# A change to a kernel

A Trainium2 kernel in Tile. Each change is traced through the code before it is run; then its result is given, and at the end why.

## The inputs

From the reference program:

~~~python
D_MODEL = 1024
BATCH = 1
SEQ = 512
DEPTH = 2
HEAD_DIM = 64
ROT_DIM = HEAD_DIM // 4
ROPE_THETA = 500000.0
EPS = 1e-6
Q_BLOCK = 128
A_HEADS = 4
IDX_HEADS = 8
IDX_DIM = 64
INDEX_TOPK = 256
B_HEADS = 4
MOBA_BLOCK = 256
MOBA_TOPK = 3
MOBA_Q_CHUNK = 16
C_HEADS = 4
C_VDIM = 2 * HEAD_DIM
D_FF = 2816
WIDTH_A = A_HEADS * HEAD_DIM
WIDTH_B = B_HEADS * HEAD_DIM
WIDTH_C = C_HEADS * C_VDIM
MIX_WIDTH = WIDTH_A + WIDTH_B + WIDTH_C
IN_SPLITS = (A_HEADS * HEAD_DIM, HEAD_DIM, HEAD_DIM, IDX_HEADS * IDX_DIM, IDX_DIM, IDX_HEADS,
             B_HEADS * HEAD_DIM, B_HEADS * HEAD_DIM, B_HEADS * HEAD_DIM,
             C_HEADS * 2 * HEAD_DIM, C_HEADS * 2 * HEAD_DIM, C_HEADS * C_VDIM,
             D_MODEL, D_MODEL, D_MODEL)
IN_WIDTH = sum(IN_SPLITS)
kernel_name = 'hybrid_dsa_moba_diffattn_macaron'
_drawn_inputs = setup_inputs
def setup_inputs(seed: int = 0) -> dict:
    key = jax.random.key(seed)
    ks = jax.random.split(key, 14)
    x = jax.random.normal(ks[0], (BATCH, SEQ, D_MODEL), jnp.float32)
    offset = jax.random.randint(ks[1], (BATCH, 1), 0, 4096, dtype=jnp.int32)
    positions = (offset + jnp.arange(SEQ, dtype=jnp.int32)[None, :]).astype(jnp.int32)
    norm_g = 1.0 + 0.02 * jax.random.normal(ks[2], (DEPTH, 3, D_MODEL), jnp.float32)
    w_in = jax.random.normal(ks[3], (DEPTH, D_MODEL, IN_WIDTH), jnp.float32) * D_MODEL ** -0.5
    qk_norm_g = 1.0 + 0.02 * jax.random.normal(ks[4], (DEPTH, 6, HEAD_DIM), jnp.float32)
    lambda_params = 0.1 * jax.random.normal(ks[5], (DEPTH, 4, HEAD_DIM), jnp.float32)
    diff_subln_g = 1.0 + 0.02 * jax.random.normal(ks[6], (DEPTH, C_VDIM), jnp.float32)
    w_branch = jnp.concatenate([
        jax.random.normal(ks[7], (DEPTH, WIDTH_A, D_MODEL), jnp.float32) * WIDTH_A ** -0.5,
        jax.random.normal(ks[8], (DEPTH, WIDTH_B, D_MODEL), jnp.float32) * WIDTH_B ** -0.5,
        jax.random.normal(ks[9], (DEPTH, WIDTH_C, D_MODEL), jnp.float32) * WIDTH_C ** -0.5], axis=1)
    w_out = jax.random.normal(ks[10], (DEPTH, D_MODEL, D_MODEL), jnp.float32) * D_MODEL ** -0.5
    ffn_w_gate = jax.random.normal(ks[11], (DEPTH, 2, D_MODEL, D_FF), jnp.float32) * D_MODEL ** -0.5
    ffn_w_up = jax.random.normal(ks[12], (DEPTH, 2, D_MODEL, D_FF), jnp.float32) * D_MODEL ** -0.5
    ffn_w_down = jax.random.normal(ks[13], (DEPTH, 2, D_FF, D_MODEL), jnp.float32) * D_FF ** -0.5
    return {'x': x, 'positions': positions, 'norm_g': norm_g, 'w_in': w_in, 'qk_norm_g': qk_norm_g,
            'lambda_params': lambda_params, 'diff_subln_g': diff_subln_g, 'w_branch': w_branch,
            'w_out': w_out, 'ffn_w_gate': ffn_w_gate, 'ffn_w_up': ffn_w_up, 'ffn_w_down': ffn_w_down}
def setup_inputs(seed=0):
    import zlib
    import numpy as np
    out = dict(_drawn_inputs(seed))
    spreads = {}
    factors = {'qk_norm_g': 3.599, 'diff_subln_g': 4.379}
    for name, (base, spread) in spreads.items():
        noise = np.random.default_rng([zlib.crc32(name.encode()), seed]).standard_normal(out[name].shape)
        drawn = base * np.exp(spread * noise) if base else spread * noise
        out[name] = __import__('jax').numpy.asarray(drawn.astype(out[name].dtype))
    for name, factor in factors.items():
        out[name] = (out[name] * factor).astype(out[name].dtype)
    return out
~~~

## The kernel

This version passes the check below. Parts that the changes do not touch are left out, as marked.

~~~python
import itertools
import math
from collections import deque
from contextlib import ExitStack, contextmanager, nullcontext
import numpy as np
import concourse.bass as bass
import concourse.tile as tile
from concourse import mybir
from concourse.masks import make_identity
from concourse._compat import with_exitstack
F32 = mybir.dt.float32
F32R = mybir.dt.float32r
BF16 = mybir.dt.bfloat16
I32 = mybir.dt.int32
AF = mybir.ActivationFunctionType
ALU = mybir.AluOpType
AX = mybir.AxisListType
P = 128
T = 512
NT = T // P
D = 1024
KD = D // P
DFF = 2816
NF = DFF // P
DEPTH = 2
HD = 64
EPS = 1e-6
TOPK = 128
NEG = -1e30
TAKEN = -3e38
WCOLS = 1024
SLOTS = 52
# ... lines 33 to 35 left out
PT = 3
ST = 2
RAW = 4
QL = 4
HL = 4
BANKS = {"mm": 2, "sc": 3, "tr": 3}
WARM = 9
RATE = 1
PICKS = 0.36
LAG_I, LAG_N = 4, 7
LAG_S, LAG_H = 4, 3
LAG_T, LAG_C, LAG_V = 3, 5, 2
AHEAD = 4
FF_PARTS = [4, 4, 4, 4, 6]
PLAIN = 4
H2 = T // 2
Q4 = KD // 2
INV_FREQ = [float.fromhex(h) for h in (
    "0x1.0000000000000p+0", "0x1.8d275e0000000p-3", "0x1.3411900000000p-5", "0x1.ddee9c0000000p-8",
    "0x1.72ba440000000p-10", "0x1.1f91f00000000p-12", "0x1.be21880000000p-15", "0x1.5a0f4e0000000p-17")]
_SPLITS = [256, 64, 64, 512, 64, 8, 256, 256, 256, 512, 512, 512, 1024, 1024, 1024]
_OFF = np.cumsum([0] + _SPLITS)
QA, KA, VA, QI, KI, WI, QB, KB, VB, QC, KC, VC, GA, GB, GC = [
    np.arange(_OFF[i], _OFF[i + 1]) for i in range(15)]
GROUPS = {
# ... lines 61 to 69 left out
def trunk_kernel(ctx, tc, xt_in, pos_in, ng_in, wgu, wdn, wgrp, wgate, wbr_s, wbr_c, wo, qkg_in, lam_in, subg_in, out):
    nc = tc.nc
    V, S, G, PE = nc.vector, nc.scalar, nc.gpsimd, nc.tensor
    const = ctx.enter_context(tc.tile_pool(name="const", bufs=1))
    big = ctx.enter_context(tc.tile_pool(name="big", bufs=1))
    wp = ctx.enter_context(tc.tile_pool(name="wp", bufs=1))
    tmp = ctx.enter_context(tc.tile_pool(name="tmp", bufs=2))
    phase = []
    sm = ctx.enter_context(tc.tile_pool(name="sm", bufs=3))
    ps = ctx.enter_context(tc.tile_pool(name="ps", bufs=1, space=bass.MemoryType.PSUM))
    dram = ctx.enter_context(tc.tile_pool(name="dram", bufs=1, space=bass.MemoryType.DRAM))
    _n = [0]
    def nm(s):
        _n[0] += 1
        return f"{s}_{_n[0]}"
    def bank(tag="mm"):
        return ps.tile([P, 512], F32, tag=tag, name=nm(tag), bufs=BANKS[tag])
    def slot(dt=F32, tag="h", cols=512):
        return big.tile([P, cols], dt, tag=tag, name=nm(tag), bufs=SLOTS)
    def temp(tag, dt=F32, cols=512, bufs=2):
        return (phase[-1] if tag in ("p0", "p1", "pt", "e", "u") else tmp).tile([P, cols], dt, tag=tag, name=nm(tag), bufs=bufs)
    zeros = tmp.tile([P, T], BF16, name="zeros", tag="t2", bufs=2)
    V.memset(zeros, 0.0)
    idle = bank("tr")
    for _ in range(WARM):
        PE.matmul(idle, zeros[:, :P], zeros, start=True, stop=True)
    ident = const.tile([P, P], F32, name="ident")
    make_identity(nc, ident)
    ident_r = const.tile([P, P], F32R, name="ident_r")
    V.tensor_copy(ident_r, ident)
    one = const.tile([P, 1], F32, name="one")
    V.memset(one, 1.0)
    ones = const.tile([P, P], F32R, name="ones")
    V.tensor_copy(ones, one.to_broadcast([P, P]))
    mean_col = const.tile([P, 1], F32, name="mean_col")
    V.memset(mean_col, 1.0 / D)
    neghalf = const.tile([P, 16], F32, name="neghalf")
    V.memset(neghalf, -0.5)
    causal = const.tile([P, 512], BF16, name="causal")
# ... lines 109 to 111 left out
    ng = const.tile([P, DEPTH * 3 * KD], F32, name="ng")
    nc.scalar.dma_start(ng, ng_in)
    qkg = const.tile([P, DEPTH * 6, HD], F32, name="qkg")
    subg = const.tile([P, DEPTH], F32, name="subg")
    x = [slot() for _ in range(KD)]
    warm = const.tile([P, 1], F32, name="warm")
    S.activation(warm, mean_col, AF.Silu)
    lam_init = [0.8 - 0.6 * math.exp(-0.3 * l) for l in range(DEPTH)]
    neg_lam = const.tile([P, DEPTH], F32, name="neg_lam")
    rc = const.tile([P, NT, 16], F32, name="rc")
    rs = const.tile([P, NT, 16], F32, name="rs")
    def tables_loads():
        lp = phase[-1].tile([P, DEPTH, 4, HD], F32, name="lp", tag="e", bufs=2)
        posi = const.tile([P, NT], I32, name="posi")
        nc.scalar.dma_start(qkg, bass.AP(tensor=qkg_in.tensor, offset=qkg_in.offset,
                                         ap=[[0, P], [1, DEPTH * 6 * HD]]))
        nc.scalar.dma_start(lp, bass.AP(tensor=lam_in.tensor, offset=lam_in.offset,
                                        ap=[[0, P], [1, DEPTH * 4 * HD]]))
        nc.scalar.dma_start(posi, pos_in)
        nc.scalar.dma_start(subg, subg_in)
        return lp, posi
    def tables(lp, posi):
        V.tensor_scalar(qkg[:, 0::2, :], qkg[:, 0::2, :], HD ** -0.5, None, op0=ALU.mult)
        lprod = tmp.tile([P, DEPTH, 2, HD], F32, name="lprod", tag="t1", bufs=T1)
        for l in range(DEPTH):
            V.tensor_tensor(lprod[:, l], lp[:, l, 0::2, :], lp[:, l, 1::2, :], op=ALU.mult)
        lsum = const.tile([P, DEPTH, 2], F32, name="lsum")
        V.reduce_sum(lsum, lprod, axis=AX.X)
        lexp = const.tile([P, DEPTH, 2], F32, name="lexp")
        S.activation(lexp, lsum, AF.Exp)
        for l in range(DEPTH):
            V.tensor_tensor(neg_lam[:, l:l + 1], lexp[:, l, 1:2], lexp[:, l, 0:1], op=ALU.subtract)
            V.tensor_scalar(neg_lam[:, l:l + 1], neg_lam[:, l:l + 1], -lam_init[l], None, op0=ALU.add)
        posf = const.tile([P, NT, 1], F32, name="posf")
        V.tensor_copy(posf.rearrange("p t o -> p (t o)"), posi)
        invf = const.tile([P, 1, 8], F32, name="invf")
        for i, f in enumerate(INV_FREQ):
            V.memset(invf[:, :, i:i + 1], f)
        ang = const.tile([P, NT, 8], F32, name="ang")
        kk = const.tile([P, NT, 8], F32, name="kk")
        V.tensor_tensor(ang, posf.to_broadcast([P, NT, 8]), invf.to_broadcast([P, NT, 8]), op=ALU.mult)
        magic = 12582912.0
        V.tensor_scalar(kk, ang, 1.0 / (2 * math.pi), magic, op0=ALU.mult, op1=ALU.add)
        V.tensor_scalar(kk, kk, -magic, None, op0=ALU.add)
        c1, c2 = 25 / 4, 17 / 512
        c3 = round((2 * math.pi - c1 - c2) * 2 ** 23) / 2 ** 23
        for c in (c1, c2, c3, 2 * math.pi - c1 - c2 - c3):
            V.scalar_tensor_tensor(ang, kk, -c, ang, op0=ALU.mult, op1=ALU.add)
        V.tensor_scalar(ang, ang, 3.1415925, -3.1415925, op0=ALU.min, op1=ALU.max)
        S.activation(rs[:, :, 8:], ang, AF.Sin)
        V.scalar_tensor_tensor(kk, ang, -1.0, ang, op0=ALU.mult, op1=ALU.max)
        V.tensor_scalar(kk, kk, -1.0, math.pi / 2, op0=ALU.mult, op1=ALU.add)
        S.activation(rc[:, :, :8], kk, AF.Sin)
        V.tensor_copy(rc[:, :, 8:], rc[:, :, :8])
        V.tensor_scalar(rs[:, :, :8], rs[:, :, 8:], -1.0, None, op0=ALU.mult)
    @contextmanager
    def behind(ins):
        traced = nc.cur_bb.bb.instructions
        start = len(traced)
        yield
        for i in nc.cur_bb.bb.instructions[start:]:
            tc.add_manual_dep(i, ins.name,
                              mybir.DependencyInfo(mybir.DependencyClass.NoSync, mybir.DependencyReason.DATA),
                              reason="behind")
    def load_w(src, cols, pieces=1):
        raw = wp.tile([P, WCOLS], F32, tag="raw", name=nm("raw"), bufs=RAW)
        hi = wp.tile([P, WCOLS], F32R, tag="hi", name=nm("hi"), bufs=HL)
        lo = wp.tile([P, WCOLS], F32R, tag="lo", name=nm("lo"), bufs=HL)
        for i in range(pieces):
            sl = slice(i * cols // pieces, (i + 1) * cols // pieces)
            nc.sync.dma_start(raw[:, sl], src[:, sl])
            S.activation(hi[:, sl], raw[:, sl], AF.Copy)
            V.tensor_tensor(lo[:, sl], raw[:, sl], hi[:, sl].bitcast(F32), op=ALU.subtract)
        return hi, lo
    def mm3(o, ah, al, bh, bl, first, last, onto=False):
        PE.matmul(o, ah, bl, start=first, stop=False, skip_group_check=onto)
        PE.matmul(o, ah, bh, start=False, stop=False, skip_group_check=onto)
        last_mm[0] = PE.matmul(o, al, bh, start=False, stop=last, skip_group_check=onto)
        return last_mm[0]
    last_mm = [None]
    class Norm:
        def __init__(self, idx):
            self.idx = idx
            self.h, self.l = {}, {}
            self.ops = {j: [] for j in range(1, 8)}
            self.acc = temp("acc", bufs=1)
            self.squared = 0
            self.stages = [self.mean_square, self.broadcast]
            self.tag = "tr" if idx % 3 == 1 else "mm"
        def gain(self, c):
            return ng[:, self.idx * KD + c:self.idx * KD + c + 1]
        def fold(self, i):
            L, R = slice(0, H2), slice(H2, T)
# ... lines 205 to 223 left out
            for j, pair, sl in ((1, b11, slice(0, H2)), (2, odd, L), (3, odd, R), (5, (ah, al), L), (7, (ah, al), R),
                                (6, (bh, bl), L), (4, (bh, bl), R)):
                self.ops[j].append(tuple(t[:, sl] for t in pair))
        def chunk(self, c, xc, squares=True):
            h, l = slot(F32R), slot(F32R)
            S.activation(h, xc, AF.Copy, scale=self.gain(c))
            V.scalar_tensor_tensor(l, xc, self.gain(c), h.bitcast(F32), op0=ALU.mult, op1=ALU.subtract)
            self.h[c], self.l[c] = h, l
            if squares:
                self.square(xc)
        def square(self, xc):
            if self.squared == 0:
                S.activation(self.acc, xc, AF.Square)
            else:
                sq = temp("t0")
                S.activation(sq, xc, AF.Square)
                V.tensor_tensor(self.acc, self.acc, sq, op=ALU.add)
            self.squared += 1
        def advance(self, mm):
            if self.stages:
                with behind(mm.ins):
                    stage = self.stages.pop(0)
                    stage()
                    if stage == self.mean_square:
                        self.diagonals()
        def mean_square(self):
            p = bank(self.tag)
            for t in range(NT):
                PE.matmul(p[:, t:t + 1], self.acc[:, t * P:(t + 1) * P], mean_col, start=True, stop=True)
            ms = sm.tile([P, NT], F32, name=nm("ms"), tag="ms")
            V.tensor_scalar(ms, p[:, :NT], EPS, None, op0=ALU.add)
            self.rn = sm.tile([P, NT, 1], F32, name=nm("rn"), tag="rn")
            G.tensor_tensor(self.rn.rearrange("p t o -> p (t o)"), ms, neghalf[:, :NT], op=ALU.pow)
        def diagonals(self):
            parts = sm.tile([P, 2, NT, 1], F32R, name=nm("rnp"), tag="rnp", bufs=1)
            V.tensor_copy(parts[:, 0], self.rn)
            V.tensor_tensor(parts[:, 1], self.rn, parts[:, 0].bitcast(F32), op=ALU.subtract)
            self.dg = [tmp.tile([P, T], F32R, tag=tag, name=nm("dg"), bufs=b) for tag, b in (("t1", T1), ("t2", 2))]
            for e, dg in enumerate(self.dg):
                V.tensor_tensor(dg.rearrange("p (t q) -> p t q", t=NT), ident_r[:, None, :].bitcast(F32).to_broadcast([P, NT, P]),
                                parts[:, e].bitcast(F32).to_broadcast([P, NT, P]), op=ALU.mult)
        def broadcast(self):
            pb = bank(self.tag)
            for e, dg in enumerate(self.dg):
                PE.matmul(pb, ones, dg, start=e == 0, stop=e == 1)
            self.rb = temp("rb", bufs=1)
            S.activation(self.rb, pb, AF.Copy)
    class Split:
        def __init__(self, tiles, src):
            self.tiles, self.src = tiles, src
            self.h = self.l = None
        def hi(self):
            self.h, self.l = self.tiles()
            S.activation(self.h, self.src, AF.Copy)
        def lo(self):
            V.tensor_tensor(self.l, self.src, self.h.bitcast(F32), op=ALU.subtract)
        def at(self, i):
            sl = slice(i * P, (i + 1) * P)
            return self.h[:, sl], self.l[:, sl]
    @contextmanager
    def in_order():
        traced = nc.cur_bb.bb.instructions
        start = len(traced)
        yield
        last = {}
        for i in traced[start:]:
            if i.engine in last:
                tc.add_manual_dep(i, last[i.engine].name,
                                  mybir.DependencyInfo(mybir.DependencyClass.NoSync, mybir.DependencyReason.DATA),
                                  reason="in order")
            last[i.engine] = i
    def raw_w():
        return wp.tile([P, WCOLS], F32, tag="raw", name=nm("raw"), bufs=RAW)
    def wide(cols=WCOLS):
        return lambda: tuple(wp.tile([P, WCOLS], F32R, tag=t, name=nm(t), bufs=HL)[:, :cols] for t in ("hi", "lo"))
    def quarter():
        return tuple(phase[-1].tile([P, 512], F32R, tag=t, name=nm(t), bufs=QL) for t in ("qhi", "qlo"))
    def hidden():
        return slot(F32R), slot(F32R)
    L, R = slice(0, H2), slice(H2, T)
    class Plain:
        def __init__(self, n, src, pieces=1):
            self.n = n
            raws = [raw_w(), raw_w()]
            self.g, self.u = (Split(wide(), r) for r in raws)
            for p in range(pieces):
                sl = slice((pieces - 1 - p) * WCOLS // pieces, (pieces - p) * WCOLS // pieces)
                for j, r in enumerate(raws):
                    nc.sync.dma_start(r[:, sl], src[:, j * WCOLS + sl.start:j * WCOLS + sl.stop])
            self.early, self.mid, self.defer, self.rest = [self.g], [], [self.u], []
        def sums(self):
            pass
        def mm(self, to, w, k, order):
            return mm3(to, *w.at(k // 2 + (0 if k % 2 else Q4)), self.n.h[k], self.n.l[k], k == order[0], k == order[-1])
        def banks(self):
            self.pg, self.pu = bank("tr"), bank("sc")
        def parts(self, to, w):
            def part(j):
                for k in (2 * j, 2 * j + 1):
                    self.mm(to, w, k, range(KD))
            return [lambda j=j: part(j) for j in range(4)]
        def first(self):
            self.banks()
            return self.parts(self.pg, self.g)
        def second(self):
            return self.parts(self.pu, self.u)
        def left(self): pass
        def right(self): pass
        def early_u(self): pass
        def late_u(self): pass
        def scaled(self):
            self.e = temp("t0")
            V.tensor_tensor(self.e, self.pg, self.n.rb, op=ALU.mult)
        def silu(self):
            self.s = temp("t1", bufs=T1)
            S.activation(self.s, self.e, AF.Silu)
        def half(self):
            V.tensor_tensor(self.s, self.s, self.n.rb, op=ALU.mult)
            self.hf = temp("t2")
        def done(self):
            V.tensor_tensor(self.hf, self.pu, self.s, op=ALU.mult)
            self.out = Split(hidden, self.hf)
    class Folded(Plain):
        def __init__(self, n, src):
            self.n = n
            ph = phase[-1]
            self.r0 = raw_w()
            self.sa = ph.tile([P, WCOLS], F32, tag="sa", name=nm("sa"), bufs=2)
            a22 = ph.tile([P, 512], F32, tag="a22", name=nm("a22"), bufs=2)
            nc.sync.dma_start(self.sa, src[:, 512:1536])
            nc.sync.dma_start(self.r0, src[:, :WCOLS])
            nc.sync.dma_start(a22, src[:, 1024:1536])
            for j in (1, 0):
                G.dma_start(self.sa[:, j * 512:(j + 1) * 512], src[:, 1536:], accum_op=ALU.add)
            self.a1, self.a22 = Split(wide(), self.r0), Split(quarter, a22)
            self.s31 = Split(wide(), self.sa)
        def sums(self):
            sb = phase[-1].tile([P, WCOLS], F32, tag="sb", name=nm("sb"), bufs=1)
            V.tensor_tensor(sb[:, :512], self.r0[:, 512:], self.sa[:, 512:], op=ALU.add)
            V.tensor_tensor(sb[:, 512:], self.r0[:, :512], sb[:, :512], op=ALU.add)
            self.s2, self.s4 = Split(quarter, sb[:, :512]), Split(quarter, sb[:, 512:])
            self.early, self.mid, self.defer, self.rest = [self.a1], [self.s2], [self.s31, self.s4], [self.a22]
        def product(self, j, to, first):
            w, at = {1: (self.a1, 4), 2: (self.a1, 0), 3: (self.s4, 0), 4: (self.a22, 0), 5: (self.s31, 4),
                     6: (self.s2, 0), 7: (self.s31, 0)}[j]
            for i in range(Q4):
                mm3(to, *w.at(at + i), *self.n.ops[j][i], first and i == 0, i == Q4 - 1, not first)
        def first(self):
            self.q, self.o = bank("sc"), bank("tr")
            ql, o = self.q[:, L], self.o
            return [lambda: self.product(1, ql, True), lambda: self.product(2, o[:, L], True), lambda: self.product(6, ql, False)]
        def second(self):
            ql, o = self.q[:, L], self.o
            return [lambda: self.product(5, o[:, R], True), lambda: self.product(7, ql, False),
                    lambda: self.product(3, o[:, R], False), lambda: self.product(4, ql, False)]
        def left(self):
            self.e = phase[-1].tile([P, T], F32, tag="e", name=nm("e"), bufs=2)
            S.activation(self.e[:, L], self.q[:, L], AF.Copy)
        def right(self):
            S.activation(self.e[:, R], self.q[:, L], AF.Copy)
        def early_u(self):
            self.up = phase[-1].tile([P, H2], F32, tag="u", name=nm("u"), bufs=2)
            S.activation(self.up, self.o[:, R], AF.Copy)
        def late_u(self):
            V.tensor_tensor(self.up, self.q[:, L], self.up, op=ALU.add)
        def scaled(self):
            V.tensor_tensor(self.e, self.e, self.o, op=ALU.add)
            V.tensor_tensor(self.e, self.e, self.n.rb, op=ALU.mult)
        def half(self):
            V.scalar_tensor_tensor(self.s, self.s, -1.0, self.n.rb, op0=ALU.mult, op1=ALU.mult)
            self.hf = temp("t2")
            V.tensor_tensor(self.hf[:, R], self.up, self.s[:, R], op=ALU.mult)
        def done(self):
            V.tensor_tensor(self.hf[:, L], self.q[:, L], self.s[:, L], op=ALU.mult)
            self.out = Split(hidden, self.hf)
    def x_from(src, c):
        nc.sync.dma_start(x[c], src[:, c, :])
        return x[c]
    def ffn(l, half, n, nxt, aside=None, x_src=None):
        with in_order():
            ffn_steps(l, half, n, nxt, aside, x_src)
    def ffn_steps(l, half, n, nxt, aside, x_src):
        ends = np.cumsum(FF_PARTS).tolist()
        starts = [0] + ends[:-1]
        cold = x_src is not None
        chunks = {}
        def load(i):
            if i < NF and i not in chunks:
                chunks[i] = (Plain(n, wgu[l, half, i], 2 if cold and i == 0 else 1) if i < PLAIN
                             else Folded(n, wgu[l, half, i]))
        def down_w(p, ds):
            cols = FF_PARTS[p] * P
            r = raw_w()
            for j, d in enumerate(ds):
                nc.sync.dma_start(r[:, j * cols:(j + 1) * cols], wdn[l, half, d, :, starts[p] * P:ends[p] * P])
            return Split(wide(cols * len(ds)), r[:, :cols * len(ds)])
        def down(o, w, at, p, ks):
            for k in ks:
                c = chunks[starts[p] + k].out
                mm3(o, *w.at(at * FF_PARTS[p] + k), c.h, c.l, k == 0, k == FF_PARTS[p] - 1)
        def residual(o, d):
            V.scalar_tensor_tensor(x[d], o, 0.5, x[d], op0=ALU.mult, op1=ALU.add)
        plan = {starts[p + 1] + 1 + t: (p, (2 * t, 2 * t + 1)) for p in range(len(FF_PARTS) - 1) for t in range(4)}
        downs = {}
        def load_down(i):
            if i in plan:
                downs[i] = down_w(*plan[i])
        pairs = deque(range(Q4))
        known = 1 if cold else 0
        if cold:
            n.chunk(0, x_from(x_src, 0), False)
            load(0)
            for c in (2, 4, 6, 1, 3, 5, 7):
                x_from(x_src, c)
            load(1)
            a = chunks[0]
            for half_, cs in ((slice(512, 1024), (2, 4, 6)), (slice(0, 512), (1, 3, 5, 7))):
                for w in (a.g, a.u):
                    if w.h is None:
                        w.h, w.l = w.tiles()
                    S.activation(w.h[:, half_], w.src[:, half_], AF.Copy)
                    V.tensor_tensor(w.l[:, half_], w.src[:, half_], w.h[:, half_].bitcast(F32), op=ALU.subtract)
                for c in cs:
                    n.chunk(c, x[c], False)
            a.banks()
            order = (0, 2, 4, 6, 1, 3, 5, 7)
            for k in order:
                a.mm(a.pg, a.g, k, order)
                a.mm(a.pu, a.u, k, order)
            chunks[1].g.hi()
            chunks[1].g.lo()
            load(2)
        else:
            load(0)
            load(1)
            chunks[0].g.hi()
            chunks[0].g.lo()
        pending = []
        for i in range(1 if cold else 0, NF + 1):
            a, b, c = chunks.get(i), chunks.get(i - 1), chunks.get(i + 1)
            load(i + 2)
            load_down(i + 1)
            fa = deque(a.first()) if a else deque()
            sb = deque(b.second()) if b and not (cold and i == 1) else deque()
            dn = plan.get(i)
            if i == NF:
                ws = [down_w(len(FF_PARTS) - 1, (d,)) for d in range(2)]
                ws[0].hi()
                ws[0].lo()
                o_tail = bank()
                fa = deque([lambda j=j: down(o_tail, ws[0], 0, len(FF_PARTS) - 1, (2 * j, 2 * j + 1)) for j in range(2)])
            def pe(units):
                if units:
                    units.popleft()()
            def act(chunk, stage):
                if chunk:
                    getattr(chunk, stage)()
            ready = [chunks[j] for j in range(i) if i > known and not hasattr(chunks[j], "s")] if i > known else []
            if a:
                for w in a.defer[:1]:
                    w.hi()
            for o, d in pending:
                residual(o, d)
            pending = []
            if cold and i == 1:
                for k in range(KD):
                    n.square(x[k])
            pe(fa)
            act(a, "left")
            if a:
                for w in a.defer[:1]:
                    w.lo()
                for w in a.defer[1:]:
                    w.hi()
            if i == known + 1:
                n.diagonals()
            pe(sb)
            act(b, "early_u")
            if a:
                for w in a.defer[1:]:
                    w.lo()
            if c:
                c.sums()
            pe(fa)
            if c:
                for w in c.early:
                    w.hi()
                for w in c.early:
                    w.lo()
            pe(sb)
            act(b, "late_u")
            pe(fa)
            act(a, "right")
            for _ in range(2 * (i > 1) if cold else 1):
                if pairs:
                    n.fold(pairs.popleft())
            if a:
                for w in a.rest:
                    w.hi()
            if i == known + 1:
                n.stages.pop(0)()
            pe(sb)
            for r in ready:
                r.scaled()
                if r is not b:
                    r.silu()
                    r.half()
                    r.done()
                    r.out.hi()
                    r.out.lo()
            if i + 1 in downs:
                downs[i + 1].hi()
            if a:
                for w in a.rest:
                    w.lo()
            if b in ready:
                b.silu()
            if i + 1 in downs:
                downs[i + 1].lo()
            os_ = []
            if dn:
                p, ds = dn
                o = bank()
                down(o, downs[i], 0, p, range(FF_PARTS[p]))
                residual(o, ds[0])
            if c:
                for w in c.mid:
                    w.hi()
            if b in ready:
                b.half()
            while fa or sb:
                pe(sb)
                pe(fa)
            if i == known:
                n.stages.pop(0)()
            if b in ready:
                b.done()
                b.out.hi()
            if dn:
                o = bank()
                down(o, downs[i], 1, p, range(FF_PARTS[p]))
                pending.append((o, ds[1]))
            if c:
                for w in c.mid:
                    w.lo()
            if b in ready:
                b.out.lo()
            if cold and i == 2:
                held = tables_loads()
            if cold and i == 3:
                tables(*held)
        p = len(FF_PARTS) - 1
        for d in range(KD):
            if d + 2 < KD:
                ws.append(down_w(p, (d + 2,)))
            if d:
                ws[d].hi()
                ws[d].lo()
            o = bank() if d else o_tail
            down(o, ws[d], 0, p, range(0 if d else 4, FF_PARTS[p]))
            residual(o, d)
            if nxt is None:
                nc.sync.dma_start(out[:, d, :], x[d])
            else:
                nxt.chunk(d, x[d])
            if aside is not None:
                nc.sync.dma_start(aside[:, d, :], x[d])
    def mixer(l, n, nxt, aside):
        goff = {}
        o_ = 0
        for name, cols in GROUPS.items():
            goff[name] = o_
            o_ += KD * len(cols)
        def per_tile(cols):
            n_ = 512 // cols
            tiles = [slot() for _ in range(NT // n_)]
            return lambda t: tiles[t // n_][:, (t % n_) * cols:(t % n_ + 1) * cols]
        def project(name):
            w_cols = len(GROUPS[name])
            kk_ = 2
            ws = []
            for k in range(0, KD, kk_):
                ws.append(load_w(wgrp[l, :, goff[name] + k * w_cols:goff[name] + (k + kk_) * w_cols], kk_ * w_cols))
            for t in range(NT):
                o = bank()
                for k in range(KD):
                    wh, wl = ws[k // kk_]
                    sl = slice((k % kk_) * w_cols, (k % kk_ + 1) * w_cols)
                    xh, xl = n.h[k][:, t * P:(t + 1) * P], n.l[k][:, t * P:(t + 1) * P]
                    PE.matmul(o[:, :w_cols], xl, wh[:, sl], start=k == 0, stop=False)
                    PE.matmul(o[:, :w_cols], xh, wh[:, sl], start=False, stop=False)
                    last_dense[0] = PE.matmul(o[:, :w_cols], xh, wl[:, sl], start=False, stop=k == KD - 1)
                    if k % 2 and k < KD - 1:
                        yield t, None
                yield t, o
        def rope(v, t, nh):
            a = sm.tile([P, 8, 16], F32, name=nm("ra"), tag="ra", bufs=2)
            b = sm.tile([P, 8, 16], F32, name=nm("rb_"), tag="rb_", bufs=2)
            ct = rc[:, t:t + 1, :].to_broadcast([P, nh, 16])
            G.tensor_tensor(a[:, :nh], v[:, :, :16], ct, op=ALU.mult)
            s0 = rs[:, t:t + 1, :8].to_broadcast([P, nh, 8])
            s1 = rs[:, t:t + 1, 8:].to_broadcast([P, nh, 8])
            G.tensor_tensor(b[:, :nh, :8], v[:, :, 8:16], s0, op=ALU.mult)
            G.tensor_tensor(b[:, :nh, 8:], v[:, :, :8], s1, op=ALU.mult)
            G.tensor_tensor(v[:, :, :16], a[:, :nh], b[:, :nh], op=ALU.add)
        def normed(o, t, spec):
# ... lines 630 to 634 left out
            ss = sm.tile([P, 8, 1], F32, name=nm("ss"), tag="ss")
# ... lines 636 to 638 left out
            def scaled():
                V.tensor_tensor(v[:, :nh], v[:, :nh], ss[:, :nh].to_broadcast([P, nh, HD]), op=ALU.mult)
                h0 = 0
                for row, hn in spec:
                    G.tensor_tensor(v[:, h0:h0 + hn], v[:, h0:h0 + hn],
                                    qkg[:, row:row + 1, :].to_broadcast([P, hn, HD]), op=ALU.mult)
                    h0 += hn
                rope(v[:, :nh], t, nh)
# ... lines 647 to 650 left out
        def defer(steps, fn):
            late.append([steps, fn])
        def tick():
            for e in late:
                e[0] -= 1
            due = [e for e in late if e[0] <= 0]
            late[:] = [e for e in late if e[0] > 0]
            with behind(last_dense[0].ins):
                for _, fn in due:
                    fn()
        def to_heads(v, nh, t, dst, lag, done):
            s = phase[-1].tile([P, 8, 2, HD], F32R, tag="st", name=nm("st"), bufs=ST)
            def split():
                S.activation(s[:, :nh, 0, :], v[:, :nh], AF.Copy)
                V.tensor_tensor(s[:, :nh, 1, :], v[:, :nh], s[:, :nh, 0, :].bitcast(F32), op=ALU.subtract)
                defer(LAG_H, turn)
            def turn():
                ps_ = [bank("tr") for _ in range(0, nh, 4)]
                for h in range(nh):
                    PE.transpose(ps_[h // 4][:, h % 4 * P:(h % 4 + 1) * P].bitcast(F32R),
                                 s[:, h].rearrange("p a d -> p (a d)"), ident_r)
                for h in sorted(range(nh), key=lambda h: (h % 4, h)):
                    nc.any.tensor_copy(dst[h][:, t * P:(t + 1) * P], ps_[h // 4][:, h % 4 * P:(h % 4 + 1) * P])
                done[0] += 1
            defer(lag, split)
        def swapped(src):
            d = slot(F32R)
            nc.sync.dma_start(d[:HD, :].bitcast(F32), src[HD:, :].bitcast(F32))
            nc.sync.dma_start(d[HD:, :].bitcast(F32), src[:HD, :].bitcast(F32))
            return d
        def scores(q, k1, k2, i):
            o = bank("sc")[:, :(i + 1) * P]
            ql = q[:, i * P:(i + 1) * P]
            PE.matmul(o, ql, k2[:, :(i + 1) * P], start=True, stop=False)
            PE.matmul(o, ql, k1[:, :(i + 1) * P], start=False, stop=True)
            return o
        def softmax_parts(q, k1, k2, i, mask, tag):
            o = scores(q, k1, k2, i)
            w = (i + 1) * P
            mx = sm.tile([P, 1], F32, name=nm("mx"), tag="mx", bufs=4)
            pr = temp(tag, bufs={"p0": P0, "p1": P1}[tag])
            V.tensor_tensor_reduce(out=pr[:, :w], in0=o, in1=mask, scale=-1.0, scalar=-TAKEN,
                                   op0=ALU.add, op1=ALU.min, accum_out=mx)
            den = sm.tile([P, 1], F32, name=nm("den"), tag="den", bufs=4)
            S.activation(pr[:, :w], pr[:, :w], AF.Exp, scale=-1.0, bias=mx, accum_out=den)
            return pr, den
        def turned(pr, i, then, lag):
            w = (i + 1) * P
            def turn():
                p = bank("tr")
                for j in range(i + 1):
                    PE.transpose(p[:, j * P:(j + 1) * P], pr[:, j * P:(j + 1) * P], ident)
                pt = temp("pt", bufs=PT)
                nc.any.tensor_copy(pt[:, :w], p[:, :w])
                then(pt)
            defer(lag, turn)
        def weighted(pr, i, v, then, lag):
            def values(pt):
                o = bank("tr")[:, :P]
                for j in range(i + 1):
                    PE.matmul(o, pt[:, j * P:(j + 1) * P], v(j), start=j == 0, stop=j == i)
                then(o)
            turned(pr, i, lambda pt: defer(LAG_V, lambda: values(pt)), lag)
        def weighted_pair(prs, i, vs, then, lag):
            pts = []
            def values():
                o = bank("tr")[:, :P]
                for j in range(i + 1):
                    for e in range(2):
                        PE.matmul(o[e * HD:(e + 1) * HD], vs[e](j), pts[e][:, j * P:(j + 1) * P], start=j == 0, stop=j == i)
                then(o)
            def collect(pt):
                pts.append(pt)
                if len(pts) == 2:
                    defer(LAG_V, values)
            for pr in prs:
# ... lines 727 to 731 left out
        wi = sm.tile([P, NT, 8], F32, name=nm("wi"), tag="wi", bufs=1)
        va = phase[-1].tile([P, NT, HD], F32, tag="va", name=nm("va"), bufs=1)
        def dense_qi():
            for t, o in project("qi"):
                if o is None:
                    yield True
                    continue
                n.advance(last_dense[0])
                v = temp("t1", bufs=T1).rearrange("p (h d) -> p h d", d=HD)
                S.activation(v, o.rearrange("p (h d) -> p h d", d=HD), AF.Copy, scale=n.rn[:, t, :])
                rope(v, t, 8)
                to_heads(v, 8, t, qis, LAG_I, ready["i"])
                yield True
        def dense_ki():
            for t, o in project("ki"):
                if o is None:
                    yield True
                    continue
                v = temp("t1", bufs=T1).rearrange("p (h d) -> p h d", d=HD)
                S.activation(v[:, 0], o[:, :HD], AF.Copy, scale=n.rn[:, t, :])
                rope(v[:, :1], t, 1)
                to_heads(v, 1, t, kis, LAG_I, ready["i"])
                S.activation(vb(t), o[:, 64:320], AF.Copy, scale=n.rn[:, t, :])
                V.tensor_scalar(wi[:, t, :], o[:, 320:328], n.rn[:, t, :], 512 ** -0.5, op0=ALU.mult, op1=ALU.mult)
                yield True
        ready = {k: [0] for k in ("i", "b", "c0", "c1", "a")}
        def dense_qk(name, rows, qs, ks):
            for t, o in project(name):
                if o is None:
                    yield True
                    continue
                v = normed(o, t, [(base + rows[0], 4), (base + rows[1], 4)])
                to_heads(v, 8, t, qs + ks, LAG_N, ready[name])
                yield True
        def dense_vc():
            for t, o in project("vc"):
                if o is None:
                    yield True
                    continue
                S.activation(vc(t), o, AF.Copy, scale=n.rn[:, t, :])
                yield True
        def dense_a():
            for t, o in project("a"):
                if o is None:
                    yield True
                    continue
                v = normed(o, t, [(base + 0, 4), (base + 1, 1)])
                to_heads(v, 5, t, qa + ka, LAG_N, ready["a"])
                S.activation(va[:, t, :], o[:, 320:384], AF.Copy, scale=n.rn[:, t, :])
                yield True
        units = {"a": 0, "b": 0, "c": 0}
        def causal_mask(i):
            return causal[:, 512 - (i + 1) * P:]
        iscore = []
        masks = [causal_mask(0)]
        def index_scores():
            ki2 = swapped(kis[0])
            for i in range(1, NT):
                w = (i + 1) * P
                acc = slot()
                for h in range(8):
# ... lines 793 to 795 left out
                    V.scalar_tensor_tensor(acc[:, :w], r[:, :w], wi[:, i, h:h + 1],
                                           causal[:, 512 - w:] if h == 0 else acc[:, :w], op0=ALU.mult, op1=ALU.add)
                    yield 1
                iscore.append(acc)
        def choose():
            for i in range(1, NT):
                w = (i + 1) * P
                acc = iscore[i - 1]
                for _ in range(TOPK // 8):
                    m8 = sm.tile([P, 8], F32, name=nm("m8"), tag="m8", bufs=4)
                    V.max(out=m8, in_=acc[:, :w])
                    V.match_replace(out=acc[:, :w], in_to_replace=m8, in_values=acc[:, :w], imm_value=TAKEN)
                    yield True
                mk = phase[-1].tile([P, w], BF16, tag=f"mask{i}", name=nm("mask"), bufs=1)
                V.tensor_scalar(mk, acc[:, :w], -2e38, NEG, op0=ALU.is_gt, op1=ALU.mult)
                masks.append(mk)
        def attend(name, qs, ks, k2s, mask, v, on):
            for pair in range(2):
                heads = 2 * pair, 2 * pair + 1
                if k2s is None:
                    k2 = {h: swapped(ks[h]) for h in heads}
                else:
                    if not k2s:
                        k2s.append(swapped(ks[0]))
                    k2 = {h: k2s[0] for h in heads}
                hi, lo = on[pair]
                for i in range(NT):
                    prs = []
                    for h in heads:
                        pr, den = softmax_parts(qs[h], ks[h], k2[h], i, mask(i), "p0")
                        rd = sm.tile([P, 1], F32, name=nm("rd"), tag="rd", bufs=4)
                        V.reciprocal(rd, den)
                        V.tensor_scalar(pr[:, :(i + 1) * P], pr[:, :(i + 1) * P], rd, None, op0=ALU.mult)
                        prs.append(pr)
                        if h % 2 == 0:
                            yield 2
                    def split(o, hi=hi[:, i * P:(i + 1) * P], lo=lo[:, i * P:(i + 1) * P]):
                        S.activation(hi, o, AF.Copy)
                        V.tensor_tensor(lo, o, hi.bitcast(F32), op=ALU.subtract)
                        units[name] += 2
                    weighted_pair(prs, i, [lambda j, h=h: v(j, h) for h in heads], split, LAG_T)
                    yield 2
        def attend_c(qs, ks, half, on):
            for hh in range(2):
                h = 2 * half + hh
                k2 = [swapped(ks[2 * hh]), swapped(ks[2 * hh + 1])]
                for i in range(NT):
# ... lines 843 to 846 left out
                    f = sm.tile([P, 1], F32, name=nm("f"), tag="f")
                    V.reciprocal(f, d1)
                    V.scalar_tensor_tensor(f, f, neg_lam[:, l:l + 1], d0, op0=ALU.mult, op1=ALU.mult)
                    r0 = sm.tile([P, 1], F32, name=nm("r0"), tag="r0", bufs=8)
# ... lines 851 to 855 left out
        def sub_norm(o, to, r0):
            V.tensor_scalar(to, o, r0, None, op0=ALU.mult)
            sq = temp("t0")
            ss = sm.tile([P, 1], F32, name=nm("css"), tag="css")
            S.activation(sq[:, :P], to, AF.Square, accum_out=ss)
            V.tensor_scalar(ss, ss, 1.0 / P, EPS, op0=ALU.mult, op1=ALU.add)
            G.tensor_tensor(ss, ss, neghalf[:, :1], op=ALU.pow)
            V.tensor_scalar(to, to, ss, 1.0 - lam_init[l], op0=ALU.mult, op1=ALU.mult)
            units["c"] += 1
        def chain(*gens):
            for g in gens:
                yield from g
# ... lines 868 to 874 left out
        def channels(on, scale):
            res = []
            for tl in on:
                p = bank("tr")
                for t in range(NT):
                    PE.transpose(p[:, t * P:(t + 1) * P], tl[:, t * P:(t + 1) * P], ident)
                h, lo = slot(F32R), slot(F32R)
                S.activation(h, p, AF.Copy, scale=scale)
                V.scalar_tensor_tensor(lo, p, scale, h.bitcast(F32), op0=ALU.mult, op1=ALU.subtract)
                res.append((h, lo))
            return res
        m = []
        def gate(b, d, dst):
            w = load_w(wgate[l, d, b], WCOLS)
            o = bank()
            for k in range(KD):
                last_dense[0] = mm3(o, w[0][:, k * P:(k + 1) * P], w[1][:, k * P:(k + 1) * P], n.h[k], n.l[k],
                                    k == 0, k == KD - 1)
                if k % 2 and k < KD - 1:
                    yield True
            V.tensor_tensor(dst, o, n.rb, op=ALU.mult)
            S.activation(dst, dst, AF.Tanh, scale=0.5)
# ... lines 897 to 911 left out
        def gated(b):
            for d in range(KD):
                g = temp("t2")
                yield from gate(b, d, g)
                yield True
                product(b, d, g)
                yield True
        ga = [slot() for _ in range(KD)]
        def gates_ahead(ds):
            for d in ds:
                yield from gate(0, d, ga[d])
                yield True
        wy = {}
        outs = {}
        def finished(b):
            if b not in outs:
                outs[b] = (lambda: on_a, lambda: on_b, lambda: channels(on_c, subg[:, l:l + 1]))[b]()
            return outs[b]
# ... lines 930 to 971 left out
        known = AHEAD
# ... lines 973 to 994 left out
    def stage(name):
        with tc.tile_pool(name=name, bufs=1) as pool:
            phase.append(pool)
            yield
            phase.pop()
    for l in range(DEPTH):
        n1, n2 = Norm(3 * l + 1), Norm(3 * l + 2)
        n3 = Norm(3 * l + 3) if l + 1 < DEPTH else None
        aside = dram.tile([P, KD, T], F32, name=nm("aside"))
# ... lines 1004 to 1036 left out
_ORDER = ["xt", "pos", "ng", "wgu", "wdn", "wgrp", "wgate", "wbr_s", "wbr_c", "wo", "qkg", "lam", "subg"]
def kernel(**inputs):
# ... lines 1039 to 1043 left out
    for name in _ORDER:
        v = np.ascontiguousarray(arrays[name])
        feed[f"in_{name}"] = v
        args.append(nc.dram_tensor(f"in_{name}", v.shape, mybir.dt.from_np(v.dtype), kind="ExternalInput").ap())
    out = nc.dram_tensor("out_xt", (P, KD, T), F32, kind="ExternalOutput").ap()
# ... lines 1049 to 1054 left out
~~~

## The check

Each version is built for the chip and then run in the instruction-level simulator with its race detector on. The run must end, and the outputs must be finite and agree with the reference within bounds. A version can fail by a data race, a semaphore race, a deadlock, NaN or inf, wrong values, a read of memory that it has not written, or a refusal by the build. The simulator fills memory that was never written with NaN and refuses most reads of bytes that still belong to an earlier tile. Tile gives a tile its slot at its first write; tiles of one tag take their slots in the order in which the code first writes them, while other ready work may be reordered; a deadlock over slots is found when the kernel is built.

## Change 1, to the kernel above

~~~diff
--- before.py
+++ after.py
@@ -142,6 +142,7 @@
         for l in range(DEPTH):
             V.tensor_tensor(neg_lam[:, l:l + 1], lexp[:, l, 1:2], lexp[:, l, 0:1], op=ALU.subtract)
             V.tensor_scalar(neg_lam[:, l:l + 1], neg_lam[:, l:l + 1], -lam_init[l], None, op0=ALU.add)
+        yield
         posf = const.tile([P, NT, 1], F32, name="posf")
         V.tensor_copy(posf.rearrange("p t o -> p (t o)"), posi)
         invf = const.tile([P, 1, 8], F32, name="invf")
@@ -153,15 +154,18 @@
         magic = 12582912.0
         V.tensor_scalar(kk, ang, 1.0 / (2 * math.pi), magic, op0=ALU.mult, op1=ALU.add)
         V.tensor_scalar(kk, kk, -magic, None, op0=ALU.add)
+        yield
         c1, c2 = 25 / 4, 17 / 512
         c3 = round((2 * math.pi - c1 - c2) * 2 ** 23) / 2 ** 23
         for c in (c1, c2, c3, 2 * math.pi - c1 - c2 - c3):
             V.scalar_tensor_tensor(ang, kk, -c, ang, op0=ALU.mult, op1=ALU.add)
         V.tensor_scalar(ang, ang, 3.1415925, -3.1415925, op0=ALU.min, op1=ALU.max)
+        yield
         S.activation(rs[:, :, 8:], ang, AF.Sin)
         V.scalar_tensor_tensor(kk, ang, -1.0, ang, op0=ALU.mult, op1=ALU.max)
         V.tensor_scalar(kk, kk, -1.0, math.pi / 2, op0=ALU.mult, op1=ALU.add)
         S.activation(rc[:, :, :8], kk, AF.Sin)
+        yield
         V.tensor_copy(rc[:, :, 8:], rc[:, :, :8])
         V.tensor_scalar(rs[:, :, :8], rs[:, :, 8:], -1.0, None, op0=ALU.mult)
     @contextmanager
@@ -313,6 +317,8 @@
             self.early, self.mid, self.defer, self.rest = [self.g], [], [self.u], []
         def sums(self):
             pass
+        def load_rest(self):
+            pass
         def mm(self, to, w, k, order):
             return mm3(to, *w.at(k // 2 + (0 if k % 2 else Q4)), self.n.h[k], self.n.l[k], k == order[0], k == order[-1])
         def banks(self):
@@ -349,14 +355,16 @@
             ph = phase[-1]
             self.r0 = raw_w()
             self.sa = ph.tile([P, WCOLS], F32, tag="sa", name=nm("sa"), bufs=2)
-            a22 = ph.tile([P, 512], F32, tag="a22", name=nm("a22"), bufs=2)
+            self.src = src
             nc.sync.dma_start(self.sa, src[:, 512:1536])
             nc.sync.dma_start(self.r0, src[:, :WCOLS])
-            nc.sync.dma_start(a22, src[:, 1024:1536])
             for j in (1, 0):
                 G.dma_start(self.sa[:, j * 512:(j + 1) * 512], src[:, 1536:], accum_op=ALU.add)
-            self.a1, self.a22 = Split(wide(), self.r0), Split(quarter, a22)
-            self.s31 = Split(wide(), self.sa)
+            self.a1, self.s31 = Split(wide(), self.r0), Split(wide(), self.sa)
+        def load_rest(self):
+            a22 = phase[-1].tile([P, 512], F32, tag="a22", name=nm("a22"), bufs=2)
+            nc.sync.dma_start(a22, self.src[:, 1024:1536])
+            self.a22 = Split(quarter, a22)
         def sums(self):
             sb = phase[-1].tile([P, WCOLS], F32, tag="sb", name=nm("sb"), bufs=1)
             V.tensor_tensor(sb[:, :512], self.r0[:, 512:], self.sa[:, 512:], op=ALU.add)
@@ -409,7 +417,7 @@
         chunks = {}
         def load(i):
             if i < NF and i not in chunks:
-                chunks[i] = (Plain(n, wgu[l, half, i], 2 if cold and i == 0 else 1) if i < PLAIN
+                chunks[i] = (Plain(n, wgu[l, half, i], 2 if cold and i == 0 else 1) if i < PLAIN + cold
                              else Folded(n, wgu[l, half, i]))
         def down_w(p, ds):
             cols = FF_PARTS[p] * P
@@ -461,17 +469,21 @@
         pending = []
         for i in range(1 if cold else 0, NF + 1):
             a, b, c = chunks.get(i), chunks.get(i - 1), chunks.get(i + 1)
+            load_down(i + 2)
             load(i + 2)
-            load_down(i + 1)
+            if c:
+                c.load_rest()
             fa = deque(a.first()) if a else deque()
             sb = deque(b.second()) if b and not (cold and i == 1) else deque()
             dn = plan.get(i)
+            last = len(FF_PARTS) - 1
             if i == NF:
-                ws = [down_w(len(FF_PARTS) - 1, (d,)) for d in range(2)]
-                ws[0].hi()
-                ws[0].lo()
-                o_tail = bank()
-                fa = deque([lambda j=j: down(o_tail, ws[0], 0, len(FF_PARTS) - 1, (2 * j, 2 * j + 1)) for j in range(2)])
+                ws = [down_w(last, (d,)) for d in range(3)]
+                os_ = [bank(), bank()]
+                for w in ws[:2]:
+                    w.hi()
+                    w.lo()
+                fa = deque([lambda j=j: down(os_[0], ws[0], 0, last, (2 * j, 2 * j + 1)) for j in range(2)])
             def pe(units):
                 if units:
                     units.popleft()()
@@ -540,26 +552,23 @@
                 b.silu()
             if i + 1 in downs:
                 downs[i + 1].lo()
-            os_ = []
+            while fa or sb:
+                pe(sb)
+                pe(fa)
+            if i == known:
+                n.stages.pop(0)()
+            if c:
+                for w in c.mid:
+                    w.hi()
+            if b in ready:
+                b.half()
+                b.done()
+                b.out.hi()
             if dn:
                 p, ds = dn
                 o = bank()
                 down(o, downs[i], 0, p, range(FF_PARTS[p]))
                 residual(o, ds[0])
-            if c:
-                for w in c.mid:
-                    w.hi()
-            if b in ready:
-                b.half()
-            while fa or sb:
-                pe(sb)
-                pe(fa)
-            if i == known:
-                n.stages.pop(0)()
-            if b in ready:
-                b.done()
-                b.out.hi()
-            if dn:
                 o = bank()
                 down(o, downs[i], 1, p, range(FF_PARTS[p]))
                 pending.append((o, ds[1]))
@@ -568,19 +577,20 @@
                     w.lo()
             if b in ready:
                 b.out.lo()
-            if cold and i == 2:
-                held = tables_loads()
-            if cold and i == 3:
-                tables(*held)
-        p = len(FF_PARTS) - 1
+            if cold and i == PLAIN:
+                pieces = tables(*tables_loads())
+            if cold and i > PLAIN:
+                next(pieces, None)
+        down(os_[0], ws[0], 0, last, (4,))
+        down(os_[1], ws[1], 0, last, range(5))
         for d in range(KD):
+            if d + 3 < KD:
+                ws.append(down_w(last, (d + 3,)))
             if d + 2 < KD:
-                ws.append(down_w(p, (d + 2,)))
-            if d:
-                ws[d].hi()
-                ws[d].lo()
-            o = bank() if d else o_tail
-            down(o, ws[d], 0, p, range(0 if d else 4, FF_PARTS[p]))
+                ws[d + 2].hi()
+                ws[d + 2].lo()
+            o = os_[d] if d < 2 else bank()
+            down(o, ws[d], 0, last, range(5 if d < 2 else 0, FF_PARTS[last]))
             residual(o, d)
             if nxt is None:
                 nc.sync.dma_start(out[:, d, :], x[d])
~~~

### Trace

1. The hunks, in order.
 - `tables` gains four `yield`s, so it becomes a generator of five segments. Tiles: `lp` (tag "e"), `lprod` ("t1") and const tiles.
 - `Plain.load_rest` is an empty method.
 - `Folded` no longer loads `a22` in its constructor. `load_rest` does, into tag "a22", bufs=2.
 - `load` uses `i < PLAIN + cold`, so chunk 4 of the cold ffn is `Plain`: two "raw" slots, banks "tr" and "sc".
 - The loop head does `load_down(i + 2)`, `load(i + 2)`, then `c.load_rest()`. At `i == NF` it makes three `ws` and two "mm" banks.
 - The loop body drains the units first, then runs `mid` hi, `half`, `done` and `out.hi`, then both downs.
 - `tables` runs from i=4. The tail uses `ws` two ahead and `os_[0]`, `os_[1]`.

2. Generator. At i=4, `pieces = tables(*tables_loads())` issues the loads and runs no body. `next(pieces, None)` then runs at i=5,6,7,8,9, which are five calls for five segments; calls from 10 to 22 return None. `rc`, `rs`, `qkg` and `neg_lam` are read in `mixer`, traced after this ffn. `ang`, `kk` and `posi` survive as generator locals. Every segment is written.

3. Does `lp` block tag "e" (two slots)? `lp` is written at the end of i=4. With chunk 4 now Plain, the first `self.e` in this tag belongs to chunk 5, at i=5, in the second slot. Chunk 6's `e` at i=6 wants `lp`'s slot; its readers, the `lprod` products, are traced on V at the end of i=5. Chunk 7's `e` wants chunk 5's slot, whose last use is `silu` at i=6. No cycle. `lprod` is written and read inside segment 1, after chunk 4's `s` was consumed by `done`.

4. `load_rest`. In iteration i, `c` is chunk i+1, fetched before `load(i + 2)`. Cold: `load(2)` precedes i=1, so c is chunk 2; at i=4, c is chunk 5, the first Folded one. Warm: at i=3, c is chunk 4. At i=20, c is chunk 21; at i=21 and 22, c is None. `c.sums()` puts `self.a22` into `rest` later in the same iteration, so the attribute exists. `rest` is read at i+1, after the DMA, under Tile's dependency. The tag's slot two back is a22(i-1), read at i-1.

5. Is Plain on chunk 4 numerically right? Plain reads `src[:, :1024]` as g and `src[:, 1024:]` as u, with `k // 2 + (0 if k % 2 else Q4)`: segment 0 is g odd, 1 g even, 2 u odd, 3 u even. Folded forms seg1+seg3, seg2+seg3, seg1+seg2+seg3 and seg0+seg1+seg2+seg3. Could the host negate u for Folded chunks only?
 - Winograd's S3 is A11-A21 and S4 is A12-S2. With a bottom row equal to minus u, those sums are exactly S3 and S4, and S1 and S2 come out negated. The product's bottom row is then minus u.
 - `Folded.half` multiplies by -1.0, undoing that sign. A layout that negated u would give plus u, and the -1.0 would spoil it.
 - The printed signs therefore fit one layout with positive u, which Plain reads correctly. `_layout` itself is left out.

6. Does chunk 4 read `n.h` after a fold has altered it? It reads at i=4 and i=5; the cold folds happen at i=2 and i=3. In the passing code, Plain chunk 3's `second` reads all of `n.h` at i=4, after the last fold, so `n.h` must survive folding. `fold` is partly left out, but `ops` takes tiles for both uses.

7. "raw" slots, four, in SP order.
 - Cold: g0 u0 g1 u1 g2 u2 g3 u3 g4 u4 D5 r5 D6 r6 D7 r7. u4 reuses u2 (read at i=2). D5 reuses g3 (early at i=2). r5 reuses u3 (defer at i=3). D6 reuses g4 (i=3). r6 reuses u4 (defer at i=4). D7 reuses r5 (i=4). r7 reuses D5 (hi/lo at i=4).
 - Warm: r4 reuses g2, D5 u2, r5 g3, D6 u3, r6 r4. Each reader needs only earlier SP loads.
 - SP may stall on sa(i+2) until s31(i) is split in iteration i. Behind it sit r0(i+2) and a22(i+1), neither needed in iteration i; D(i+1) was issued at i-1. That leaves no circular wait.

8. "hi"/"lo", four each. The write order in the loop is unchanged: s31(i), a1(i+1), D(i+1). The end runs D20, s31_20, a1_21, s31_21, W0, W1, W2, W3. W0 reuses D20 (i=20); W1 reuses a1_21 (`first` at i=21); W2, at d=0, reuses s31_20 (`second` at i=21); W3 reuses s31_21 (`second` at i=22); W4, split at d=2, reuses W0, finished at d=0. All these matmuls precede on PE. Raws W0 to W2 find free slots at i=22, W3 takes the fourth, and W4 waits only on W0's split.

9. Moved downs. `downs[i]` was split at i-1. Its inputs end at chunk i-2 for t=0, finished at i-1. The two "mm" banks: o2(i) needs the slot of o2(i-1), whose residual runs at the head of iteration i. `b.out.hi` is now traced before both downs and may need hidden slots; part p's slots already came free only at its second down, which was traced after `out.hi` before too. PE's downs do not wait for this `out.hi`, so a stall on S resolves. `mid` hi's quarter slot is that of s4(i-1), whose product 3 ran in `second` earlier in this iteration.

10. Tail accumulation. `os_[0]` takes k=0..3 in iteration 22, (4,) after it, then `range(5, 6)`; `os_[1]` takes range(5), then 5. Start falls only at k=0 and stop only at k=5. The PSUM page of the Trainium skill says a starting matmul clears bits over its own bank and quadrants, so these two open groups, each over a whole bank on all 128 partitions, need separate banks; the "mm" tag gives them two. Chunk 20's output exists from i=21, and chunk 21's is written at i=22 before the d loop. The bank at d=2 waits for the residual of d=0. The last pending residual runs at i=21, so both banks are free at 22.

11. Names. The old `os_ = []` is gone, so nothing clobbers the banks. `last` and `ws` are set before their lambdas run. `ws[d + 2]` is present: three at the start, and d+3 appended each trip up to 7.

12. No fault is found. The riskiest new access is chunk 4 read as Plain, closed by the `-1.0` in `Folded.half` together with the plus sums, which imply one common weight layout; what remains is the unseen `_layout`. The forecast is a pass.

Verdict before the run: it passes the check (chance of passing: 88 in 100).

### Result

The version passed the check. It also gave the right result on a Trainium2 chip.

## Why change 1 passed

A near version deadlocked:

~~~text
DeadlockException: Deadlock detected!
Tile e_187_838 (needed by I-839, InstActivation from kernel.py::389) is waiting for a slot of tag 'e' of pool 'ff00' (bufs=2); all of that tag's slots are held by e_160_696, lp_662.
Tile raw_206_979 (needed by I-980, InstDMACopy from kernel.py::426) is waiting for a slot of tag 'raw' of pool 'wp' (bufs=4); all of that tag's slots are held by raw_152_668, raw_153_671, raw_179_809, raw_180_812.
If the tiles on a line above must be live at the same time, raise bufs= for their tag or give some of them another tag.
  line 1059, in kernel: with tile.TileContext(nc) as tc:
~~~

From that version to this one:

~~~diff
--- before.py
+++ after.py
@@ -580,5 +580,5 @@
             if cold and i == PLAIN:
                 pieces = tables(*tables_loads())
-            if cold and i > PLAIN + 2:
+            if cold and i > PLAIN:
                 next(pieces, None)
         down(os_[0], ws[0], 0, last, (4,))
~~~

The easiest break was `lp`, which shares tag 'e' (two slots) with the `self.e` that `Folded.left` writes. `ffn` runs under `in_order`, so each engine keeps the traced order.

The second slot goes to chunk 5's `e`, written at i=5. At i=6, `act(a, "left")` for chunk 6 is traced before chunk 5's `scaled` and `silu`, so it cannot wait for chunk 5's slot and must take `lp`'s. The line `if cold and i > PLAIN:` puts the first `next(pieces, None)` at the end of i=5. Segment 1, with the `lprod` products that read `lp`, thus precedes chunk 6's `left`.

The near version's `i > PLAIN + 2` moves that first call to the end of i=7. `lp` then stays held through i=6. The message agrees: `e_187_838`, needed by an activation, waits while `e_160_696` and `lp_662` hold the tag. These are likely chunk 6's and chunk 5's `e`. Chunk 5's `silu` stands behind the stalled `left` on ScalarE, and the `lp` products stand behind i=6 work on VectorE. The raw line, I-980, is likely a consequence.

The rule comes from the code's `in_order` and the message: a slot's last reader must not be ordered behind the write that waits for the slot.

The trace in hindsight. The forecast was right. Step 3 decided it: it named tag "e", its two slots, chunk 5 in the second, and `lp`'s readers at the end of i=5, exactly what the near version breaks. Step 12 ranks chunk 4 as `Plain` as riskiest; that layout reading was inferred from signs, since `_layout` is left out, and the pass settles it. Step 6 leaned on `fold`, partly left out, and step 3's `lprod` on the unprinted T1. The slot doubts of steps 7 to 9 are settled by the build, and the split accumulation of step 10 by the right result in the simulator and on the chip.

To carry over. When work is spread over later loop trips under a fixed per-engine order, check that no borrowed tile's last reader is ordered behind the write that needs its slot, counting that tag's slots trip by trip.
